# A change to a kernel

A Trainium2 kernel in Tile for eight cores. Each change is traced through the code before it is run; then its result is given, and at the end why.

## The inputs

From the reference program:

~~~python
D_MODEL = 2048
BATCH = 1
SEQ = 512
DEPTH = 2
HEAD_DIM = 128
H_FOX = 6
H_DSA = 6
H_MEM = 4
D_FOX = H_FOX * HEAD_DIM
D_DSA = H_DSA * HEAD_DIM
D_MEMG = H_MEM * HEAD_DIM
D_MIX = D_FOX + D_DSA + D_MEMG
IDX_HEADS = 16
IDX_DIM = 64
INDEX_TOPK = 256
N_MEM = 256
Q_BLOCK = 128
ROPE_THETA = 10000.0
LN_EPS = 1e-5
ALPHA = (2 * DEPTH) ** 0.25
BETA = (8 * DEPTH) ** -0.25
NEG = -1e30
SPLITS = (
    D_FOX, D_FOX, D_FOX, D_FOX, H_FOX,
    D_DSA, D_DSA, D_DSA, D_DSA,
    IDX_HEADS * IDX_DIM, IDX_DIM, IDX_HEADS,
    D_MEMG, D_MEMG,
)
N_IN = sum(SPLITS)
kernel_name = "hybrid_fox_dsa_memory_deepnorm"
_drawn_inputs = setup_float32
def setup_float32(seed: int = 0) -> dict:
    key = jax.random.key(0)
    ks = jax.random.split(key, 8)
    x = jax.random.normal(ks[0], (BATCH, SEQ, D_MODEL), jnp.float32)
    mem = jax.random.normal(ks[1], (BATCH, N_MEM, D_MODEL), jnp.float32)
    w_in = jax.random.normal(ks[2], (DEPTH, D_MODEL, N_IN), jnp.float32) * D_MODEL ** -0.5
    b_forget = 3.0 + 0.5 * jax.random.normal(ks[3], (DEPTH, H_FOX), jnp.float32)
    w_mem_kv = jax.random.normal(ks[4], (DEPTH, D_MODEL, 2 * D_MEMG), jnp.float32) * D_MODEL ** -0.5
    w_out = jax.random.normal(ks[5], (DEPTH, D_MIX, D_MODEL), jnp.float32) * (D_MIX ** -0.5) * BETA
    ln_gain = 1.0 + 0.05 * jax.random.normal(ks[6], (DEPTH, D_MODEL), jnp.float32)
    ln_bias = 0.02 * jax.random.normal(ks[7], (DEPTH, D_MODEL), jnp.float32)
    return {"x": x, "mem": mem, "w_in": w_in, "b_forget": b_forget, "w_mem_kv": w_mem_kv,
            "w_out": w_out, "ln_gain": ln_gain, "ln_bias": ln_bias}
def setup_float32(seed=0):
    import zlib
    import numpy as np
    out = dict(_drawn_inputs(seed))
    spreads = {}
    factors = {'mem': 3.724, 'b_forget': 22.944, 'w_mem_kv': 3.653}
    for name, (base, spread) in spreads.items():
        noise = np.random.default_rng([zlib.crc32(name.encode()), seed]).standard_normal(out[name].shape)
        drawn = base * np.exp(spread * noise) if base else spread * noise
        out[name] = __import__('jax').numpy.asarray(drawn.astype(out[name].dtype))
    for name, factor in factors.items():
        out[name] = (out[name] * factor).astype(out[name].dtype)
    return out
def setup_inputs():
    return {k: jnp.asarray(v).astype(jnp.bfloat16) for k, v in setup_float32(0).items()}
~~~

## The kernel

This version passes the check below.

~~~python
import numpy as np
import ml_dtypes
import concourse.bass as bass
import concourse.tile as tile
from concourse import mybir
BF = mybir.dt.bfloat16
F32 = mybir.dt.float32
ALU = mybir.AluOpType
ACTF = mybir.ActivationFunctionType
AX = mybir.AxisListType
G8 = [list(range(8))]
NEG = -1e30
ALPHA = float((2 * 2) ** 0.25)
EPS = 1e-5
QSCALE = float(128 ** -0.5)
NK = (256, 256, 384, 512)
MSPAN = ((0, 256), (128, 256), (256, 384), (256, 512))
MOFF = (0, 256, 384, 512)
def input_shard_spec():
    return {}
def _tables():
    def tab(half):
        inv = (np.float32(10000.0) ** (-np.arange(half, dtype=np.float32) / np.float32(half))).astype(np.float32)
        ang = np.arange(512, dtype=np.float32)[:, None] * inv[None, :]
        c, s = np.cos(ang).T, np.sin(ang).T
        return np.concatenate([c, c], 0), np.concatenate([s, s], 0)
    c128, s128 = tab(64)
    c64, s64 = tab(32)
    c64, s64 = np.concatenate([c64, c64], 0), np.concatenate([s64, s64], 0)
    pos = np.arange(512)
    caus = np.where(pos[:, None] >= pos[None, :], 0.0, NEG).astype(np.float32)
    per = np.zeros((8, 128, 2432), np.float32)
    own = np.zeros((8, 128, 130), np.float32)
    for r in range(8):
        dsa = 3 <= r < 6
        per[r, :, 256:768] = c128 if dsa else 1.0
        per[r, :, 768:1280] = s128 if dsa else 0.0
        m = np.zeros((128, 4, 512), np.float32)
        if r < 6:
            m[:] = caus.reshape(4, 128, 512).transpose(1, 0, 2)
        else:
            m[:, :, 256:] = NEG
        if r < 3:
            for t in range(2):
                for part in range(3):
                    per[r, 32 * part + 2 * r + t, 2048 + t * 128:2048 + t * 128 + 128] = -1.0
        if dsa:
            per[r, :, 2304:2432] = np.eye(128, dtype=np.float32)
        for b, (m0, m1) in enumerate(MSPAN):
            per[r, :, 1280 + MOFF[b]:1280 + MOFF[b] + m1 - m0] = m[:, b, m0:m1]
        rows = (128 * np.arange(4)[:, None] + 16 * r + np.arange(16)[None, :]).reshape(-1)
        for kh in range(2):
            per[r, 64 * kh:64 * kh + 64, 0:256] = caus[rows, 256 * kh:256 * kh + 256]
        own[r, :, 0:64], own[r, :, 64:128] = c64[:, rows], s64[:, rows]
        own[r, :, 128], own[r, :, 129] = not dsa, QSCALE * (not dsa)
    bf = ml_dtypes.bfloat16
    return per.reshape(1024, -1).astype(bf), own.reshape(1024, 130)
def _consts():
    rm = np.zeros((128, 128), np.float32)
    r64 = np.zeros((128, 128), np.float32)
    for m in range(64):
        rm[m + 64, m] = -1.0
        rm[m, m + 64] = 1.0
    for b in (0, 64):
        for m in range(32):
            r64[b + m + 32, b + m] = -1.0
            r64[b + m, b + m + 32] = 1.0
    e = np.tile(np.eye(64, dtype=np.float32), (2, 1))
    i1 = np.eye(128, dtype=np.float32)
    hi = np.float32(ml_dtypes.bfloat16(1.0 / QSCALE))
    return np.concatenate([i1, rm, r64, -i1, -hi * i1, -(np.float32(1.0 / QSCALE) - hi) * i1, e], 1).astype(ml_dtypes.bfloat16)
def kernel(tc, ins, outs):
    nc = tc.nc
    x, mem, w_in = ins["x"], ins["mem"], ins["w_in"]
    b_f, w_mem, w_out = ins["b_forget"], ins["w_mem_kv"], ins["w_out"]
    ln_g, ln_b = ins["ln_gain"], ins["ln_bias"]
    out = outs[0]
    per_np, own_np = _tables()
    cst_d = nc.inline_tensor(_consts(), name="cst")
    per_d = nc.inline_tensor(per_np, name="per")
    otab_d = nc.inline_tensor(own_np, name="otab")
    pid = nc.sync.partition_id()
    col_off = nc.sync.snap(256 * pid)
    iq_off = nc.sync.snap(6150 + 128 * pid)
    pid128 = nc.sync.snap(128 * pid)
    ge3 = (pid + 5) // 8
    ge6 = (pid + 2) // 8
    q_off = nc.sync.snap(256 * pid + 2310 * ge3 + 3408 * ge6)
    g_off = nc.sync.snap(2304 + 256 * pid + 2310 * ge3 + 1616 * ge6)
    k_off = nc.sync.snap(768 + 256 * pid + 2310 * ge3)
    m_off = nc.sync.snap(256 * (pid % 2))
    pid32 = nc.sync.snap(32 * pid)
    pe_pid = nc.tensor.partition_id()
    dv_row = nc.vector.snap(16 * nc.vector.partition_id())
    pe_x = nc.tensor.snap(((pe_pid + 2) // 8) * 4096)
    with (
        tc.sbuf_pool(name="cst", bufs=1) as cp,
        tc.sbuf_pool(name="wts", bufs=1) as wp,
        tc.sbuf_pool(name="act", bufs=1) as ap,
        tc.sbuf_pool(name="wk2", bufs=2) as wk,
        tc.sbuf_pool(name="wk3", bufs=5) as wk3,
        tc.psum_pool(name="pmm", bufs=3) as pmm,
        tc.psum_pool(name="pss", bufs=2) as pss,
        tc.psum_pool(name="ppt", bufs=2) as ppt,
        tc.psum_pool(name="pms", bufs=1) as pms,
    ):
        dma = nc.sync.dma_start
        def put(cc, dsts, srcs, pat="R p f -> S p R f", sizes=None):
            sems = [T["free"].pop(0) for _ in dsts] if cc is T.get("cc") else cc.sems
            inc = [cc.remote_dma_broadcast_einops(d, s, remote_sem=q, repeat=pat, sizes=sizes) for q, d, s in zip(sems, dsts, srcs)]
            for q, n, d in zip(sems, inc, dsts):
                cc.wait_inc(q, n, acquire=[d])
        def gather(dsts, srcs, pat="R p f -> S p R f", sizes=None):
            with tc.collective(replica_groups=G8, shared_outs=list(dsts), sems=len(dsts)) as cc:
                put(cc, dsts, srcs, pat, sizes)
        def alltoall(dst, src):
            with tc.collective(replica_groups=G8, shared_outs=[dst[:]], sems=1) as cc:
                (rs,) = cc.sems
                inc = cc.remote_dma_broadcast_einops(dst[:], src[:], remote_sem=rs, rearrange="R p S f -> S p R f")
                cc.wait_inc(rs, inc, acquire=[dst[:]])
        def gated(ins_, on):
            if on is not None:
                tc.add_manual_dep(ins_.ins, on.ins.name, mybir.DependencyInfo(mybir.DependencyClass.Sync, mybir.DependencyReason.DATA), reason="dma order")
        vw = lambda a: a.rearrange("(t p) n -> p t n", p=128)
        def load(W, nm, l, on=None):
            wi = w_in[l]
            if nm == "sm":
                t = W[nm] = wp.tile([128, 16, 102], BF, name=f"wsm{l}")
                nc.gpsimd.memset(t[:, :, 80:96], 0.0)
                gated(dma(out=t[:, :, 0:80], in_=vw(w_in[l, :, 7174:7254])), on)
                gated(dma(out=t[:, :, 96:102], in_=vw(w_in[l, :, 3072:3078])), on)
            elif nm == "iq":
                t = W[nm] = wp.tile([128, 16, 128], BF, name=f"wiq{l}")
                gated(dma(out=t[:], in_=vw(w_in[l, :, bass.ds(iq_off, 128)])), on)
            elif nm == "o":
                t = W[nm] = wp.tile([128, 16, 256], BF, name="wo")
                gated(dma(out=t[:], in_=vw(w_out[l, :, bass.ds(col_off, 256)])), on)
            elif nm in "qg":
                t = W[nm] = wp.tile([128, 16, 256], BF, name=f"w{nm}{l}")
                gated(dma(out=t[:], in_=vw(w_in[l, :, bass.ds(q_off if nm == "q" else g_off, 256)])), on)
        def load_kv(W, l, on=None, what="kv"):
            for nm in what:
                W[nm] = wp.tile([128, 16, 256], BF, name=f"w{nm}")
            with tc.If(pid < 6) as cmp:
                for nm in what:
                    d = nm == "v"
                    gated(dma(out=W[nm][:], in_=vw(w_in[l, :, bass.ds(k_off + 768 * d, 256)])), on)
            with cmp.Else():
                for nm in what:
                    d = nm == "v"
                    gated(dma(out=W[nm][:], in_=vw(w_mem[l, :, bass.ds(m_off + 512 * d, 256)])), on)
        cst = cp.tile([128, 832], BF, name="cstt")
        dma(out=cst[:, 0:128], in_=cst_d[:, 0:128])
        xr = cp.tile([128, 4, 256], BF, name="xr")
        xv = x[0, :, bass.ds(col_off, 256)].rearrange("(b p) c -> p b c", p=128)
        for hf in range(2):
            dma(out=xr[:, 2 * hf:2 * hf + 2, :], in_=xv[:, 2 * hf:2 * hf + 2, :])
        ident, rm, r64, nident = (cst[:, i * 128:i * 128 + 128] for i in range(4))
        isq, e2 = cst[:, 512:768], cst[:, 768:832]
        WS = [{}, {}]
        bfc = cp.tile([128, 2], BF, name="bfc")
        otab = cp.tile([128, 130], F32, name="otabt")
        lof = otab[:, 128:130]
        mrow = cp.tile([32, 2048], BF, name="mrow")
        pcs = cp.tile([128, 1280], BF, name="pcs")
        cau2, cost, sint = pcs[:, 0:256], pcs[:, 256:768], pcs[:, 768:1280]
        per = cp.tile([128, 1152], BF, name="pert")
        flg = per[:, 1024:1152]
        gbc = cp.tile([128, 2, 2], BF, name="gbc")
        gbf = cp.tile([128, 2, 2], F32, name="gbf")
        gbr = cp.tile([128, 2, 256], BF, name="gbr")
        def ln_consts(on):
            for i, src in enumerate((ln_g, ln_b)):
                gated(dma(out=gbc[:, i, :], in_=src[0, bass.ds(col_off, 256)].rearrange("(j p) -> p j", p=128)), on)
                gated(dma(out=gbr[:, i, :], in_=src[1:2, bass.ds(col_off, 256)].to_broadcast([128, 256])), on)
        XM = [cp.tile([128, 2, 16, 256], BF, name=f"XM{hf}") for hf in range(2)]
        XF = [t[:].rearrange("p s t f -> p (s t f)") for t in XM]
        nc.gpsimd.memset(XM[1][:, 1], 0.0)
        bff = cp.tile([128, 2], F32, name="bff")
        ones6 = cp.tile([128, 1], F32, name="ones6")
        nc.vector.memset(ones6[:], 1.0)
        mhalf = cp.tile([128, 2], F32, name="mhalf")
        nc.vector.memset(mhalf[:], -0.5)
        qbd = cp.tile([128, 8, 128], BF, name="qbd")
        nc.vector.memset(qbd[:], 0.0)
        csp = cp.tile([128, 512], BF, name="csp")
        nc.vector.memset(csp[:], 0.0)
        smo = cp.tile([128, 64], F32, name="smo")
        nc.vector.memset(smo[:], 0.0)
        T = {}
        ORD = [(j, r) for j in range(2) for r in range(8)]
        fr = slice(64, 70)
        def spread(l, hf, xn):
            pt = [ppt.tile([128, 256], BF, name="xTps", tag="pt") for j in range(2)]
            xo = T["xo", l, hf] = ap.tile([128, 2, 256], BF, name=f"xo{l}{hf}")
            for j in range(2):
                for b in range(2):
                    mm = nc.tensor.transpose(pt[j][:, b * 128:b * 128 + 128], xn[:, b, j * 128:j * 128 + 128], ident)
                if l and j == 0:
                    nc.scalar.activation(out=xo[:, j, :], in_=pt[j][:], func=ACTF.Identity, scale=gbf[:, 0, j:j + 1], bias=gbf[:, 1, j:j + 1])
                elif l:
                    nc.vector.tensor_scalar(out=xo[:, j, :], in0=pt[j][:], scalar1=gbf[:, 0, j:j + 1], scalar2=gbf[:, 1, j:j + 1],
                                            op0=ALU.mult, op1=ALU.add)
                elif j == 0:
                    nc.scalar.copy(xo[:, j, :], pt[j][:])
                else:
                    nc.vector.tensor_copy(xo[:, j, :], pt[j][:])
            return mm
        def send(l, hfs):
            gather([XM[hf][:, 0, j * 8:j * 8 + 8, :] for hf in hfs for j in range(2)], [T["xo", l, hf][:, j, :] for hf in hfs for j in range(2)])
        def mem_T():
            ps = ppt.tile([128, 16, 32], BF, name="mTps", tag="pt")
            for j in range(2):
                for r in range(8):
                    mm = nc.tensor.transpose(ps[:, j * 8 + r, :], mrow[:, (2 * r + j) * 128:(2 * r + j) * 128 + 128], ident[0:32, 0:32])
            mo = ap.tile([128, 16, 32], BF, name="mTo", tag="xo10")
            nc.vector.tensor_copy(mo[:], ps[:])
            return mo, mm
        def mem_send(mo):
            gather([XM[0][:, 1, j * 8:j * 8 + 8, :].rearrange("p t (r f) -> p t r f", f=32) for j in range(2)],
                   [mo[:, j * 8:j * 8 + 8, :] for j in range(2)], "R p t f -> S p t R f")
        def small(l):
            W = WS[l]
            xw = ap.tile([128, 16, 64], BF, name="xw")
            pk = pss.tile([128, 512], F32, name="pk", tag="s")
            wsm = W["sm"]
            for hf in range(2):
                for j in range(2):
                    nc.vector.tensor_copy(xw[:, j * 8:j * 8 + 8, hf * 32:hf * 32 + 32].rearrange("p t (b q) -> p t b q", b=2),
                                          XM[hf][:, 0, j * 8:j * 8 + 8, :].rearrange("p t (b q) -> p t b q", b=2)[:, :, :, bass.ds(dv_row, 16)])
            for n, (j, r) in enumerate(ORD):
                xs = xw[:, j * 8 + r, :]
                mm = nc.tensor.matmul(pk[0:102, 0:64], wsm[:, 2 * r + j, :], xs, start=n == 0, stop=n == 15, skip_group_check=True)
            ikb = ap.tile([64, 64], BF, name="ikb")
            nc.scalar.copy(ikb[:], pk[0:64, 0:64])
            iwb = ap.tile([128, 64], BF, name="iwb")
            nc.scalar.copy(iwb[64:80, :], pk[64:80, 0:64])
            pk2 = pss.tile([128, 512], F32, name="pk2", tag="s")
            nc.tensor.matmul(pk2[0:64, 128:192], r64[0:64, 0:64], ikb[:], start=True, stop=True, skip_group_check=True)
            nc.tensor.matmul(pk2[0:64, 64:80], iwb[64:80, :], ident[64:80, 64:80], start=True, stop=True, skip_group_check=True)
            ika = ap.tile([64, 64], F32, name="ika")
            nc.vector.tensor_tensor(ika[:], pk[0:64, 0:64], otab[0:64, 0:64], op=ALU.mult)
            ikc = ap.tile([64, 64], F32, name="ikc")
            nc.vector.tensor_tensor(ikc[:], pk2[0:64, 128:192], otab[0:64, 64:128], op=ALU.mult)
            nc.vector.tensor_tensor(smo[0:64, :], ika[:], ikc[:], op=ALU.add)
            f6 = slice(96, 102)
            if l == 0:
                gated(nc.vector.tensor_copy(bff[96:102, :], bfc[96:102, :]), mm)
            zf = ap.tile([128, 64], F32, name="zf")
            nc.vector.tensor_scalar(out=zf[f6], in0=pk[f6, 0:64], scalar1=bff[f6, l:l + 1], scalar2=None, op0=ALU.add)
            za = ap.tile([128, 64], F32, name="za")
            nc.scalar.activation(out=za[f6], in_=zf[f6], func=ACTF.Abs)
            nc.scalar.activation(out=za[f6], in_=za[f6], func=ACTF.Exp, scale=-1.0)
            nc.scalar.activation(out=za[f6], in_=za[f6], func=ACTF.Ln, bias=1.0)
            nc.vector.scalar_tensor_tensor(out=smo[fr, :], in0=zf[f6], scalar=0.0, in1=za[f6], op0=ALU.min, op1=ALU.subtract)
            sma = T["sma", l] = ap.tile([128, 8, 64], F32, name="sma")
            gather([sma[:]], [smo[:]])
            wsl = ap.tile([128, 8], F32, name="wsl")
            iwv = pk2[0:64, 64:80].rearrange("p (j t) -> p t j", t=2)
            for t in range(2):
                nc.vector.tensor_copy(wsl[t * 64:t * 64 + 64, :], iwv[:, t])
            wd = T["wd", l] = ap.tile([128, 8, 64], BF, name="wd")
            nc.vector.tensor_tensor(wd[:], e2.unsqueeze(1).to_broadcast([128, 8, 64]), wsl[:].unsqueeze(2).to_broadcast([128, 8, 64]), op=ALU.mult)
        def small_q(l):
            W = WS[l]
            pi = pss.tile([128, 512], F32, name="pi", tag="s")
            for hf in range(2):
                for n, (j, r) in enumerate(ORD):
                    mm = nc.tensor.matmul(pi[:, hf * 256:hf * 256 + 256], W["iq"][:, 2 * r + j, :], XM[hf][:, 0, j * 8 + r, :],
                                          start=hf == 0 and n == 0, stop=n == 15, skip_group_check=True)
            iqs = ap.tile([128, 8, 4, 16], BF, name="iqs")
            nc.scalar.copy(iqs[:], pi[:].rearrange("p (h s f) -> p s h f", h=4, s=8))
            iqr = T["iqr", l] = ap.tile([128, 8, 64], BF, name="iqr")
            alltoall(iqr, iqs[:].rearrange("p s h f -> p s (h f)"))
        def index(l):
            iqr, sma, wd = (T[n, l] for n in ("iqr", "sma", "wd"))
            pri = pss.tile([128, 512], F32, name="prq", tag="s")
            nc.tensor.matmul(pri[:], r64, iqr[:].rearrange("p s f -> p (s f)"), start=True, stop=True)
            c_, s_ = (otab[:, o:o + 64].unsqueeze(1).to_broadcast([128, 8, 64]) for o in (0, 64))
            ia = ap.tile([128, 8, 64], F32, name="ia", tag="ft0")
            nc.vector.tensor_tensor(ia[:], iqr[:], c_, op=ALU.mult)
            ic = ap.tile([128, 8, 64], F32, name="ic", tag="ft1")
            nc.vector.tensor_tensor(ic[:], pri[:].rearrange("p (s f) -> p s f", s=8), s_, op=ALU.mult)
            for t in range(2):
                sl = slice(t * 64, t * 64 + 64)
                nc.vector.tensor_tensor(qbd[sl, :, sl], ia[sl], ic[sl], op=ALU.add)
            ki = ap.tile([128, 4, 8, 16], BF, name="ki")
            kiv = sma[0:64].rearrange("p r (h f) -> p h r f", h=4)
            nc.vector.tensor_copy(ki[0:64], kiv)
            nc.scalar.copy(ki[64:128], kiv)
            kif = ki[:].rearrange("p h r f -> p (h r f)")
            psc = pms.tile([128, 512], F32, name="psc", tag="ms")
            for j in range(8):
                p = (ppt if j % 2 else pss).tile([128, 512], F32, name="pix", tag="pt" if j % 2 else "s")
                nc.tensor.matmul(p[:], qbd[:, j, :], kif, start=True, stop=True)
                rl = wk.tile([128, 512], BF, name="rl")
                if j % 2 == 0:
                    nc.scalar.activation(out=rl[:], in_=p[:], func=ACTF.Relu)
                else:
                    nc.vector.tensor_scalar(out=rl[:], in0=p[:], scalar1=0.0, scalar2=None, op0=ALU.max)
                for kh in range(2):
                    nc.tensor.matmul(psc[kh * 64:kh * 64 + 64, 0:256], wd[:, j, :], rl[:, kh * 256:kh * 256 + 256],
                                     start=j == 0, stop=j == 7, skip_group_check=True)
            sco = T["sco", l] = ap.tile([128, 256], F32, name="sco")
            nc.vector.tensor_tensor(sco[:], psc[:, 0:256], cau2, op=ALU.add)
        def topk(l):
            sco = T["sco", l]
            srt = ap.tile([128, 128], F32, name="srt")
            wrk = ap.tile([128, 256], F32, name="wrk")
            for it in range(16):
                nc.vector.max(out=srt[:, it * 8:it * 8 + 8], in_=sco[:] if it == 0 else wrk[:])
                if it < 15:
                    nc.vector.match_replace(out=wrk[:], in_to_replace=srt[:, it * 8:it * 8 + 8],
                                            in_values=sco[:] if it == 0 else wrk[:], imm_value=-3e38)
            oth = ap.tile([64, 128], F32, name="oth")
            nc.vector.tensor_copy(oth[:], srt[64:128, :])
            mx = ap.tile([64, 128], F32, name="mx")
            nc.vector.tensor_tensor(mx[:], srt[0:64, :], oth[:, ::-1], op=ALU.max)
            thr = ap.tile([128, 1], F32, name="thr")
            thm = ap.tile([64, 1], F32, name="thm")
            nc.vector.tensor_reduce(out=thm[:], in_=mx[:], axis=AX.X, op=ALU.min)
            for kh in range(2):
                nc.vector.tensor_scalar(out=thr[kh * 64:kh * 64 + 64, :], in0=thm[:], scalar1=-1e29, scalar2=None, op0=ALU.max)
            mb = ap.tile([128, 256], BF, name="mb")
            nc.vector.tensor_scalar(out=mb[:], in0=sco[:], scalar1=thr[:], scalar2=NEG, op0=ALU.is_lt, op1=ALU.mult)
            msk = T["msk", l] = ap.tile([128, 8, 256], BF, name="msk")
            gather([msk[:]], [mb[:]], "R (g p) k -> S (R p) g k", sizes={"p": 16})
        def decay(l):
            lf = wk.tile([128, 4, 8, 16], F32, name="lf", tag="fc")
            nc.scalar.copy(lf[fr], T["sma", l][fr].rearrange("p r (h f) -> p h r f", h=4))
            cum = wk.tile([128, 512], F32, name="cum", tag="fa")
            nc.vector.tensor_tensor_scan(out=cum[fr], data0=ones6[fr].to_broadcast([6, 512]), data1=lf[fr].rearrange("p h r f -> p (h r f)"),
                                         initial=0.0, op0=ALU.mult, op1=ALU.add)
            nc.scalar.copy(csp[fr, :], cum[fr])
            res = wk.tile([128, 512], F32, name="res", tag="fc")
            nc.vector.tensor_tensor(res[fr], cum[fr], csp[fr, :], op=ALU.subtract)
            mdb = ap.tile([128, 512], BF, name="mdb")
            nc.scalar.copy(mdb[fr], res[fr])
            nc.scalar.copy(csp[0:6, :], mdb[fr])
            nc.vector.tensor_tensor(res[fr], res[fr], mdb[fr], op=ALU.subtract)
            nc.scalar.copy(csp[32:38, :], res[fr])
        def proj(l, hf, what):
            W = WS[l]
            X = XM[hf]
            tb = lambda t: t[:, 256 * hf:256 * hf + 256].unsqueeze(1).to_broadcast([128, 2, 256])
            v2 = lambda t: t.rearrange("p (h f) -> p h f", h=2)
            def mms(nm, own):
                p = pmm.tile([128, 512], F32, name=f"p{nm}", tag="mm")
                for h in range(2):
                    for n, (j, r) in enumerate(ORD):
                        c = (j * 8 + r) * 256
                        rhs = X[:, 0, j * 8 + r, :] if own else XF[hf][:, c:c + 4352][:, bass.ds(pe_x, 256)]
                        mm = nc.tensor.matmul(p[:, h * 256:h * 256 + 256], W[nm][:, 2 * r + j, h * 128:h * 128 + 128], rhs,
                                              start=h == 0 and n == 0, stop=n == 15, skip_group_check=True)
                        if h == 0 and n == 8:
                            T["on", l, hf, nm] = mm
                        if nm == "g" and hf and (h, n) == ((0, 8), (1, 0))[l]:
                            gated(mm, T["mk", l])
                        if nm == "q" and l and not hf and (h, n) == (1, 12):
                            gated(mm, T["xt", 1])
                return p, mm
            if what == 'q':
                qT = T["q", l, hf] = ap.tile([128, 2, 512], BF, name=f"qT{hf}")
                p, mm = mms("q", True)
                qb = wk.tile([128, 512], BF, name="qb")
                nc.scalar.mul(qb[:], p[:], QSCALE)
                pr_ = pmm.tile([128, 512], F32, name="pqr", tag="mm")
                nc.tensor.matmul(pr_[:], rm, qb[:], start=True, stop=True)
                rb = wk.tile([128, 512], BF, name="rb")
                nc.scalar.copy(rb[:], pr_[:])
                qa = wk.tile([128, 512], BF, name="qa", tag="ba")
                eng = nc.gpsimd if hf else nc.vector
                eng.tensor_tensor(v2(qa[:]), v2(qb[:]), tb(cost), op=ALU.mult)
                eng.tensor_tensor(v2(rb[:]), v2(rb[:]), tb(sint), op=ALU.mult)
                eng.tensor_tensor(qT[:, 0, :], qa[:], rb[:], op=ALU.add)
                for i in range(2):
                    nc.tensor.matmul(p[:], isq[:, i * 128:i * 128 + 128], qb[:], start=False, stop=i == 1, skip_group_check=True)
                nc.scalar.activation(out=qT[:, 1, :], in_=p[:], func=ACTF.Copy, scale=lof[:, 1:2])
            if what == 'g':
                gs = T["g", l, hf] = ap.tile([128, 512], BF, name=f"gs{hf}")
                p, mm = mms("g", True)
                th = wk.tile([128, 512], F32, name="th", tag="fa")
                nc.scalar.activation(out=th[:], in_=p[:], func=ACTF.Tanh, scale=0.5)
                if hf:
                    gf = p
                else:
                    gf = wk.tile([128, 512], F32, name="gf", tag="fc")
                    nc.scalar.copy(gf[:], p[:])
                nc.vector.scalar_tensor_tensor(out=gs[:], in0=th[:], scalar=1.0, in1=gf[:], op0=ALU.add, op1=ALU.mult)
            if what == 'k':
                kT = T["k", l, hf] = ap.tile([128, 512], BF, name=f"kT{hf}")
                p, mm = mms("k", False)
                if l and hf == 0:
                    load(W, "o", l, mm)
                kb = wk.tile([128, 512], BF, name="kb", tag="qb")
                nc.scalar.copy(kb[:], p[:])
                pr_ = pmm.tile([128, 512], F32, name="pkr", tag="mm")
                nc.tensor.matmul(pr_[:], rm, kb[:], start=True, stop=True)
                rb = wk.tile([128, 512], BF, name="rb")
                nc.scalar.copy(rb[:], pr_[:])
                ka = wk.tile([128, 512], BF, name="ka", tag="ba")
                nc.gpsimd.tensor_tensor(v2(ka[:]), v2(kb[:]), tb(cost), op=ALU.mult)
                nc.gpsimd.tensor_tensor(v2(rb[:]), v2(rb[:]), tb(sint), op=ALU.mult)
                nc.gpsimd.tensor_tensor(kT[:], ka[:], rb[:], op=ALU.add)
                if hf == 0:
                    kL = T["kl", l] = ap.tile([128, 512], BF, name="kL")
                    nc.tensor.matmul(p[:], nident, kb[:], start=False, stop=True, skip_group_check=True)
                    nc.scalar.activation(out=kL[:], in_=p[:], func=ACTF.Copy, scale=lof[:, 0:1])
            if what == 'v':
                V = T["v", l, hf] = ap.tile([128, 2, 256], BF, name=f"V{hf}")
                p, mm = mms("v", False)
                vb = wk.tile([128, 512], BF, name="vb", tag="qb")
                nc.scalar.copy(vb[:], p[:])
                pvt = ppt.tile([128, 2, 256], BF, name="pvt", tag="pt")
                for h in range(2):
                    for st in range(2):
                        nc.tensor.transpose(pvt[:, st, h * 128:h * 128 + 128], vb[:, h * 256 + st * 128:h * 256 + st * 128 + 128], ident)
                nc.scalar.copy(V[:], pvt[:])
        def attend(l, hf):
            qT, gs, msk, kL = T["q", l, hf], T["g", l, hf], T["msk", l], T["kl", l]
            yT = ap.tile([128, 512], BF, name=f"yT{hf}")
            for bb in range(2):
                b = 2 * hf + bb
                nk = NK[b]
                nkt = nk // 128
                for h in range(2):
                    rows = slice(h * 256 + bb * 128, h * 256 + bb * 128 + 128)
                    h2 = slice(h * 256, h * 256 + 256)
                    S = (pmm if h else pss).tile([128, 512], F32, name="S", tag="mm" if h else "s")
                    def acc(sl, a, k, first=False, last=False):
                        return nc.tensor.matmul(S[sl], a, k, start=first, stop=last, skip_group_check=True)
                    full = slice(None)
                    acc((full, slice(0, nk)), per[:, 768 + h * 128:896 + h * 128], csp[:, 0:nk], first=True)
                    m0, m1 = MSPAN[b]
                    acc((full, slice(m0, m1)), ident, per[:, MOFF[b]:MOFF[b] + m1 - m0])
                    acc((full, slice(0, 256)), qT[:, 0, rows], T["k", l, 0][:, h2])
                    acc((full, slice(0, 256)), qT[:, 1, rows], T["k", l, 0][:, h2])
                    acc((full, slice(0, 256)), qT[:, 0, rows], kL[:, h2])
                    if hf:
                        acc((full, slice(256, nk)), qT[:, 0, rows], T["k", l, 1][:, h * 256:h * 256 + nk - 256])
                    for kh in range(1 + hf):
                        n = min(256, (b + 1) * 128 - kh * 256)
                        mk = acc((full, slice(kh * 256, kh * 256 + n)), flg, msk[:, kh * 4 + b, 0:n], last=True)
                    if b == 1 and h == 1:
                        T["mk", l] = mk
                    if l == 0 and b == 0 and h == 0:
                        load(WS[1], "g", 1, mk)
                    nm = wk3.tile([128, 1], F32, name="nm")
                    nc.vector.tensor_reduce(out=nm[:], in_=S[:, 0:nk], axis=AX.X, op=ALU.max, negate=True)
                    P = wk3.tile([128, 512], BF, name="P")
                    sm = wk3.tile([128, 1], F32, name="sm")
                    nc.scalar.activation(out=P[:, 0:nk], in_=S[:, 0:nk], func=ACTF.Exp, bias=nm[:], accum_out=sm[:])
                    ri = wk3.tile([128, 1], F32, name="ri")
                    nc.vector.reciprocal(ri[:], sm[:])
                    D = wk3.tile([128, 128], BF, name="D")
                    nc.vector.tensor_scalar(out=D[:], in0=ident, scalar1=ri[:], scalar2=0.5 / ALPHA, op0=ALU.mult, op1=ALU.mult)
                    PT = ppt.tile([128, 4, 128], F32, name="PT", tag="pt")
                    for kt in range(nkt):
                        nc.tensor.matmul(PT[:, kt, :], P[:, kt * 128:kt * 128 + 128], D[:], start=True, stop=True)
                    PTs = wk3.tile([128, 4, 128], BF, name="PTs")
                    nc.scalar.copy(PTs[:, 0:nkt], PT[:, 0:nkt])
                    for kt in range(nkt):
                        nc.tensor.matmul(PT[:, 0, :], T["v", l, kt // 2][:, kt % 2, h * 128:h * 128 + 128], PTs[:, kt, :],
                                         start=kt == 0, stop=kt == nkt - 1, skip_group_check=True)
                    nc.vector.tensor_tensor(yT[:, rows], PT[:, 0, :], gs[:, rows], op=ALU.mult)
            yall = T["y", l, hf] = ap.tile([128, 8, 512], BF, name=f"yall{hf}")
            if hf == 0:
                gather([yall[:]], [yT[:]])
            T["yT", hf] = yT
        def outp(l, hf):
            W, yall, xo = WS[l], T["y", l, hf], T["xo", l, hf]
            z = (pms if hf else pmm).tile([128, 512], F32, name="z", tag="ms" if hf else "mm")
            zb = [z[:, b * 256:b * 256 + 256] for b in range(2)]
            for b in range(2):
                for j in range(2):
                    nc.tensor.matmul(zb[b][:, j * 128:j * 128 + 128], xo[:, j, b * 128:b * 128 + 128], ident,
                                     start=b == 0 and j == 0, stop=False, skip_group_check=True)
            T["z", l, hf] = zb
            for b in range(2):
                for h in range(2):
                    for r in range(8):
                        o = h * 256 + b * 128
                        mm = nc.tensor.matmul(zb[b], yall[:, r, o:o + 128], W["o"][:, 2 * r + h, :],
                                              start=False, stop=h == 1 and r == 7, skip_group_check=True)
                        if hf and l == 0 and b and h == 0 and r == 0:
                            gated(mm, T["xt", 0])
            T["zm"] = mm
        def stats(l, hf, on=None):
            zb = T["z", l, hf]
            st = ap.tile([128, 12], F32, name=f"st{hf}")
            for b in range(2):
                gated(nc.vector.bn_stats(out=st[:, b * 6:b * 6 + 6], in_=zb[b]), on)
            put(T["cc"], [T["sta", l, hf][:]], [st[:]])
        def norm(l, hf):
            zb, sta = T["z", l, hf], T["sta", l, hf]
            mv = ap.tile([128, 2, 2], F32, name=f"mv{hf}")
            for b in range(2):
                agg = nc.vector.bn_aggr(out=mv[:, b, :], in_=sta[:, :, b * 6:b * 6 + 6])
            var = ap.tile([128, 2], F32, name=f"var{hf}")
            nc.vector.tensor_scalar(out=var[:], in0=mv[:, :, 1], scalar1=EPS / (ALPHA * ALPHA), scalar2=None, op0=ALU.add)
            rs = ap.tile([128, 2], F32, name=f"rs{hf}")
            nc.gpsimd.tensor_tensor(rs[:], var[:], mhalf[:], op=ALU.pow)
            if l == 0:
                nmr = ap.tile([128, 2], F32, name=f"nmr{hf}")
                nc.vector.scalar_tensor_tensor(out=nmr[:], in0=mv[:, :, 0], scalar=-1.0, in1=rs[:], op0=ALU.mult, op1=ALU.mult)
                xn = T["xn", hf] = ap.tile([128, 2, 256], BF, name=f"xn{hf}")
                nc.vector.tensor_scalar(out=xn[:, 1, :], in0=zb[1], scalar1=mv[:, 1, 0:1], scalar2=rs[:, 1:2], op0=ALU.subtract, op1=ALU.mult)
                nc.scalar.activation(out=xn[:, 0, :], in_=zb[0], func=ACTF.Identity, scale=rs[:, 0:1], bias=nmr[:, 0:1])
                return
            fin = T["fin", hf]
            fo = ap.tile([128, 2, 256], BF, name=f"fo{hf}", tag=f"xn{hf}")
            t = ap.tile([128, 2, 256], F32, name=f"ft{hf}", tag=f"ft{hf}")
            for b in range(2):
                nc.vector.scalar_tensor_tensor(out=t[:, b, :], in0=zb[b], scalar=mv[:, b, 0:1], in1=gbr[:, 0, :], op0=ALU.subtract, op1=ALU.mult)
            for b in range(2):
                nc.vector.scalar_tensor_tensor(out=fo[:, b, :], in0=t[:, b, :], scalar=rs[:, b:b + 1], in1=gbr[:, 1, :], op0=ALU.mult, op1=ALU.add)
            put(T["cc"], [fin[:, b] for b in range(2)], [fo[:, b, :] for b in range(2)])
        def store(hf, on=None):
            for b in range(2):
                r0 = (2 * hf + b) * 128
                gated(nc.sync.dma_start(out=out[0, r0:r0 + 128, :], in_=T["fin", hf][:, b].rearrange("p r c -> p (r c)")), on if b else None)
        with tc.block(schedule_with_timeline_sim=True):
            load(WS[0], "q", 0)
            spread(0, 0, xr[:, 0:2, :])
            mm = spread(0, 1, xr[:, 2:4, :])
            send(0, (0, 1))
            gated(dma(out=mrow[:], in_=mem[0, bass.ds(pid32, 32), :]), mm)
            gated(dma(out=cst[:, 128:832], in_=cst_d[:, 128:832]), mm)
            load(WS[0], "iq", 0, mm)
            load(WS[0], "sm", 0, mm)
            gated(dma(out=bfc[96:102, :], in_=b_f.rearrange("l h -> h l")), mm)
            gated(dma(out=otab[:], in_=otab_d[bass.ds(pid128, 128), :]), mm)
            gated(dma(out=pcs[:], in_=per_d[bass.ds(pid128, 128), 0:1280]), mm)
            proj(0, 0, "q")
            mo, mm = mem_T()
            load(WS[0], "g", 0, mm)
            for l in range(2):
                if l == 0:
                    small_q(l)
                    small(l)
                    mem_send(mo)
                    proj(0, 1, "q")
                else:
                    small(l)
                    small_q(l)
                    proj(l, 0, "q")
                    load_kv(WS[1], 1, T["on", 1, 0, "q"], "k")
                    proj(l, 0, "g")
                    load_kv(WS[1], 1, T["on", 1, 0, "g"], "v")
                index(l)
                topk(l)
                if l == 0:
                    proj(l, 0, "g")
                    on = T["on", 0, 0, "g"]
                    load_kv(WS[0], 0, on)
                    gated(dma(out=per[:], in_=per_d[bass.ds(pid128, 128), 1280:2432]), on)
                    load(WS[0], "o", 0, on)
                    for nm in ("sm", "iq", "q"):
                        load(WS[1], nm, 1, on)
                    ln_consts(on)
                decay(l)
                for w, hf in (("k", 0), ("v", 0)) if l == 0 else (("k", 0), ("v", 0), ("q", 1)):
                    proj(l, hf, w)
                for w in "kv":
                    proj(l, 1, w)
                attend(l, 0)
                proj(l, 1, "g")
                attend(l, 1)
                for hf in range(2):
                    T["sta", l, hf] = ap.tile([128, 8, 12], F32, name=f"sta{hf}")
                    if l:
                        T["fin", hf] = wp.tile([128, 2, 8, 256], BF, name=f"fin{hf}", tag=("wq0", "wg0")[hf])
                y1 = T["y", l, 1]
                if l == 0:
                    nxt = [[XM[hf][:, 0, j * 8:j * 8 + 8, :] for j in range(2)] for hf in range(2)]
                else:
                    nxt = [[T["fin", hf][:, b] for b in range(2)] for hf in range(2)]
                with tc.collective(replica_groups=G8, shared_outs=[y1[:], T["sta", l, 0][:], T["sta", l, 1][:], *nxt[0], *nxt[1]], sems=7) as cc:
                    T["cc"], T["free"] = cc, list(cc.sems)
                    put(cc, [y1[:]], [T["yT", 1][:]])
                    outp(l, 0)
                    stats(l, 0)
                    if l == 0:
                        gated(nc.vector.tensor_copy(gbf[:], gbc[:]), T["mk", 0])
                    norm(l, 0)
                    if l == 0:
                        T["xt", 0] = spread(1, 0, T["xn", 0])
                        put(cc, nxt[0], [T["xo", 1, 0][:, j, :] for j in range(2)])
                    outp(l, 1)
                    stats(l, 1)
                    if l:
                        store(0, T["zm"])
                    norm(l, 1)
                    if l == 0:
                        T["xt", 1] = spread(1, 1, T["xn", 1])
                        put(cc, nxt[1], [T["xo", 1, 1][:, j, :] for j in range(2)])
                    T["cc"] = None
                if l:
                    store(1)
~~~

## The check

Each version is built for the chip and then run in the instruction-level simulator with its race detector on. The run must end, and the outputs must be finite and agree with the reference within bounds. A version can fail by a data race, a semaphore race, a deadlock, NaN or inf, wrong values, a read of memory that it has not written, or a refusal by the build. The simulator fills memory that was never written with NaN and refuses most reads of bytes that still belong to an earlier tile. Tile gives a tile its slot at its first write; tiles of one tag take their slots in the order in which the code first writes them, while other ready work may be reordered; a deadlock over slots is found when the kernel is built. The race detector takes semaphore waits and drains, with what follows from them, as order. Queue order serves between TensorE's matmuls and transposes, except in the row-tile case below; on another engine it does not order a compute instruction's write after an earlier compute instruction's read, whatever the distance. It also counts as data races, when nothing orders them, two engines on one PSUM bank and 32-partition quadrant, reads included; two matmuls from different row tiles of one tiling mode into one bank and quadrant; and two Pool instructions in which different Q7 cores both read or both write the same 16 partitions, the cores being counted from each operand's start partition. A wait on an engine's compute instruction covers its earlier compute instructions. Most reads of SBUF or PSUM bytes last written under another tensor's name are refused, padding included.

## Change 1, to the kernel above

~~~diff
--- before.py
+++ after.py
@@ -3,6 +3,7 @@
 import concourse.bass as bass
 import concourse.tile as tile
 from concourse import mybir
+from concourse.replica_groups import get_cc_xor_peer_info
 BF = mybir.dt.bfloat16
 F32 = mybir.dt.float32
 ALU = mybir.AluOpType
@@ -508,17 +509,58 @@
                 nc.scalar.activation(out=xn[:, 0, :], in_=zb[0], func=ACTF.Identity, scale=rs[:, 0:1], bias=nmr[:, 0:1])
                 return
             fin = T["fin", hf]
-            fo = ap.tile([128, 2, 256], BF, name=f"fo{hf}", tag=f"xn{hf}")
+            fo = fin[:, 0]
             t = ap.tile([128, 2, 256], F32, name=f"ft{hf}", tag=f"ft{hf}")
             for b in range(2):
                 nc.vector.scalar_tensor_tensor(out=t[:, b, :], in0=zb[b], scalar=mv[:, b, 0:1], in1=gbr[:, 0, :], op0=ALU.subtract, op1=ALU.mult)
             for b in range(2):
                 nc.vector.scalar_tensor_tensor(out=fo[:, b, :], in0=t[:, b, :], scalar=rs[:, b:b + 1], in1=gbr[:, 1, :], op0=ALU.mult, op1=ALU.add)
-            put(T["cc"], [fin[:, b] for b in range(2)], [fo[:, b, :] for b in range(2)])
+            cc, sem = T["cc"], T["free"].pop(0)
+            for arm in tc.SwitchCoreId([mybir.EngineType.Pool], n=128):
+                r = arm.logical % 8
+                if r:
+                    to = get_cc_xor_peer_info(arm.logical, r)
+                    cc.remote_dma(fin[:, r], fin[:, 0], remote_sem=sem, pid=to.peer_pid, routing_id=to.peer_routing_id, dma_engine_mask=to.peer_dma_mask)
+                else:
+                    inc = sum(bin(get_cc_xor_peer_info(arm.logical + q, q).peer_dma_mask).count("1") for q in range(1, 8))
+                    cc.wait_inc(sem, inc, acquire=[fin[:]])
         def store(hf, on=None):
-            for b in range(2):
-                r0 = (2 * hf + b) * 128
-                gated(nc.sync.dma_start(out=out[0, r0:r0 + 128, :], in_=T["fin", hf][:, b].rearrange("p r c -> p (r c)")), on if b else None)
+            with tc.If(pid == 0):
+                for b in range(2):
+                    r0 = (2 * hf + b) * 128
+                    gated(nc.sync.dma_start(out=out[0, r0:r0 + 128, :].rearrange("p (r c) -> p r c", r=8), in_=T["fin", hf][:, :, b, :]), on if b else None)
+        def finish(l):
+            for hf in range(2):
+                T["sta", l, hf] = ap.tile([128, 8, 12], F32, name=f"sta{hf}")
+                if l:
+                    T["fin", hf] = wp.tile([128, 8, 2, 256], BF, name=f"fin{hf}", tag=("wq0", "wg0")[hf])
+            y1 = T["y", l, 1]
+            if l == 0:
+                nxt = [[XM[hf][:, 0, j * 8:j * 8 + 8, :] for j in range(2)] for hf in range(2)]
+            else:
+                nxt = [[T["fin", hf][:]] for hf in range(2)]
+            with tc.collective(replica_groups=G8, shared_outs=[y1[:], T["sta", l, 0][:], T["sta", l, 1][:], *nxt[0], *nxt[1]], sems=3 + len(nxt[0]) * 2) as cc:
+                T["cc"], T["free"] = cc, list(cc.sems)
+                put(cc, [y1[:]], [T["yT", 1][:]])
+                outp(l, 0)
+                stats(l, 0)
+                if l == 0:
+                    gated(nc.vector.tensor_copy(gbf[:], gbc[:]), T["mk", 0])
+                norm(l, 0)
+                if l == 0:
+                    T["xt", 0] = spread(1, 0, T["xn", 0])
+                    put(cc, nxt[0], [T["xo", 1, 0][:, j, :] for j in range(2)])
+                outp(l, 1)
+                stats(l, 1)
+                if l:
+                    store(0, T["zm"])
+                norm(l, 1)
+                if l == 0:
+                    T["xt", 1] = spread(1, 1, T["xn", 1])
+                    put(cc, nxt[1], [T["xo", 1, 1][:, j, :] for j in range(2)])
+                T["cc"] = None
+            if l:
+                store(1)
         with tc.block(schedule_with_timeline_sim=True):
             load(WS[0], "q", 0)
             spread(0, 0, xr[:, 0:2, :])
@@ -566,34 +608,6 @@
                 attend(l, 0)
                 proj(l, 1, "g")
                 attend(l, 1)
-                for hf in range(2):
-                    T["sta", l, hf] = ap.tile([128, 8, 12], F32, name=f"sta{hf}")
-                    if l:
-                        T["fin", hf] = wp.tile([128, 2, 8, 256], BF, name=f"fin{hf}", tag=("wq0", "wg0")[hf])
-                y1 = T["y", l, 1]
                 if l == 0:
-                    nxt = [[XM[hf][:, 0, j * 8:j * 8 + 8, :] for j in range(2)] for hf in range(2)]
-                else:
-                    nxt = [[T["fin", hf][:, b] for b in range(2)] for hf in range(2)]
-                with tc.collective(replica_groups=G8, shared_outs=[y1[:], T["sta", l, 0][:], T["sta", l, 1][:], *nxt[0], *nxt[1]], sems=7) as cc:
-                    T["cc"], T["free"] = cc, list(cc.sems)
-                    put(cc, [y1[:]], [T["yT", 1][:]])
-                    outp(l, 0)
-                    stats(l, 0)
-                    if l == 0:
-                        gated(nc.vector.tensor_copy(gbf[:], gbc[:]), T["mk", 0])
-                    norm(l, 0)
-                    if l == 0:
-                        T["xt", 0] = spread(1, 0, T["xn", 0])
-                        put(cc, nxt[0], [T["xo", 1, 0][:, j, :] for j in range(2)])
-                    outp(l, 1)
-                    stats(l, 1)
-                    if l:
-                        store(0, T["zm"])
-                    norm(l, 1)
-                    if l == 0:
-                        T["xt", 1] = spread(1, 1, T["xn", 1])
-                        put(cc, nxt[1], [T["xo", 1, 1][:, j, :] for j in range(2)])
-                    T["cc"] = None
-                if l:
-                    store(1)
+                    finish(0)
+        finish(1)
~~~

### Trace

1. The hunks in order.
- Import: `get_cc_xor_peer_info`, evaluated at build time.
- `norm`, l=1: `fo` becomes `fin[:, 0]`, so tag `xn{hf}` has no second tile. The broadcast `put` becomes a `SwitchCoreId` on Pool with 128 arms, using one semaphore.
- `store`: wrapped in `tc.If(pid == 0)`, with a new view of `out` and `fin`.
- `finish(l)`: the old tail as a function; `fin` is now [128, 8, 2, 256], `nxt` for l=1 is the whole `fin`, and `sems=3 + len(nxt[0]) * 2`.
- Loop: `finish(0)` inside the block, `finish(1)` after the block closes.

2. Space and tag. Old `fin` was 2·8·256 = 4096 elements of BF, 8192 bytes per partition. New `fin` is 8·2·256 = 4096, also 8192. The tags `wq0` and `wg0` hold weight tiles of 16·256 = 4096 elements, so the slots do not grow. Tag `xn{hf}` keeps the l=0 tile of 2·256 elements. Nothing is added.

3. Do the semaphores suffice? For l=0, `len(nxt[0])` is 2, giving 7. The pops are 1 for y1, 1 for stats 0, 2 for nxt[0], 1 for stats 1 and 2 for nxt[1], which makes 7. For l=1, `len(nxt[0])` is 1, giving 5: 1 for y1, 1 for stats 0, 1 in `norm(1,0)`, 1 for stats 1 and 1 in `norm(1,1)`. Both counts are exact, and `T["free"]` never pops from an empty list. All cores pop in the same build, so `sem` names the same index everywhere.

4. Who sends to whom? An arm with logical id L runs on core L. Core 3: r = 3, peer `get_cc_xor_peer_info(3, 3)`, and 3 xor 3 = 0, so it writes core 0's `fin[:, 3]` from its own `fin[:, 0]`. Core 1: 1 xor 1 = 0, slot 1. Core 7: 7 xor 7 = 0, slot 7. An arm with L = 11 has r = 3 and 11 xor 3 = 8, the first core of its group of eight. Core 0 takes the else arm, sends nothing, and keeps its own columns in slot 0. Thus core 0 ends with slot r holding core r's columns 256r to 256r+255, seven senders in seven disjoint slots.

5. Can the wait be met by too few, or never? Core 0 sums the set bits of the mask of `get_cc_xor_peer_info(0 + q, q)` for q = 1 to 7. Those are the same calls the senders use: sender q calls with (q, q). If each engine in the mask contributes one increment, the sum is exactly the total. The Trainium skill states that each participating engine's last descriptor is a strongly ordered +1 to the semaphore, landing after that engine's data, and that only the full count shows that everything landed. A count of the set bits fits that. How `remote_dma` itself counts is not printed. With this count, the wait needs every one of the seven sends, so no partial set satisfies it. One semaphore serves several transfers in flight, yet it is waited on only once for the total, so mixing does no harm. hf=0 and hf=1 use different semaphores.

6. Do the senders' sources hold data? The two final `scalar_tensor_tensor` write `fo[:, 0, :]` and `fo[:, 1, :]`, which are `fin[:, 0, 0, :]` and `fin[:, 0, 1, :]`. `remote_dma(..., fin[:, r], fin[:, 0])` comes after and names `fin[:, 0]`, so Tile sees a read after write under the same tile and supplies the wait. The shapes match: [128, 2, 256] each. The output is BF in SBUF on VectorE, legal, and the in0 operands are still PSUM `zb` and SBUF `t`, as before.

7. May the local write to `fin[:, 0]` collide with an incoming write? On core 0 the incoming slots are 1 to 7, and slot 0 is local only. On the other cores nothing arrives. The local write to a tile listed in `shared_outs` comes inside the collective, where the old weights in that slot must already be free. The wq0 readers are `proj(0, ., "q")` and the wg0 readers `proj(0, ., "g")`, long done. `shared_outs` still lists the whole of `fin`, so a peer cannot write before core 0's slot is announced. No pair without order is visible.

8. Core 0's Pool now waits inside the arm for hf=0. Can that hang? The peers' sends for hf=0 need `T["sta", 1, 0]` from all cores, core 0 included. Core 0's `stats(1, 0)` put was issued before `norm(1, 0)`. Peers need nothing later from core 0 to reach their first send: the y1 put also precedes it. After the wait, core 0 goes on to `stats(1, 1)`, which the peers wait for in `norm(1, 1)` only after their hf=0 sends in program order. The wait graph has no cycle. The peers' arm has no `wait_inc`, and their end is covered by Tile's final drain.

9. Does `store` read what was landed? `wait_inc(sem, inc, acquire=[fin[:]])` covers all eight slots on core 0 and stands before the store in code. Under `tc.If(pid == 0)` the DMA reads `fin[:, :, b, :]`, [128, 8, 256], against `out[...]` split as `p (r c) -> p r c` with r=8, c=256. Column 256r+c goes to slot r, which is right by step 4. Rows are r0 = 0, 128, 256, 384. On cores 1 to 7 the store is skipped, so their slots 1 to 7, never written, are never read. `out` is written by core 0 only, where it was written by all. Whether the check reads any other core's output is not printed. `pid` is the register already used by `tc.If(pid < 6)`, and `gated` with a dependency from outside an If occurs in `load_kv` too.

10. Does leaving the block break a dependency? `finish(1)` uses `WS[1]["o"]`, `T["y", 1, 0]`, `T["yT", 1]` and `T["xo", 1, .]`, all written earlier under their own names. The manual dependencies on `T["mk", 0]` and `T["xt", 0]` run only at l=0; for l=1 only `T["zm"]`, made in `finish(1)` itself, is used. `T["zm"]` is the last `outp(1, 1)` matmul and precedes `store(0)`. The names resolve: `finish` is defined after `store`, and `outp`, `stats` and `norm` precede it. Work outside a block already exists at the kernel's head.

11. PSUM: `z` for hf=0 in `pmm` and for hf=1 in `pms` are untouched, as are their readers. The XBAR hazard between transposes and remote writes does not arise, since no DMA transposes are issued.

12. Weighing. No certain fault was found. The riskiest new access is core 0's read of `fin` slots 1 to 7, closed by `cc.wait_inc(sem, inc, acquire=[fin[:]])` with a sum built from the senders' own masks. The remaining doubts are the builder's acceptance of an acquire in one arm only, the increment of `remote_dma`, and outputs left unwritten on the other seven cores. The forecast is a pass.

Verdict before the run: it passes the check (chance of passing: 66 in 100).

### Result

The version passed the check.

## Why change 1 passed

A near version read memory that it had not written, or went out of bounds:

~~~text
concourse.bass_interp.WorkerFailure: Worker process crashed during simulation: 2 (exit code 1), 4 (exit code 1), 5 (exit code 1), 6 (exit code 1), 7 (exit code 1)
Worker 2 raised RuntimeError: Attempt to read data for sbuf tensor fin0_1959 (id: 286) accessed memory that's potentially conflicting with
- wq0_155 (line 140, id: 24)
(The other workers' errors are in this exception's `raised`, and on stderr.)
~~~

From that version to this one:

~~~diff
--- before.py
+++ after.py
@@ -526,7 +526,8 @@
                     cc.wait_inc(sem, inc, acquire=[fin[:]])
         def store(hf, on=None):
-            for b in range(2):
-                r0 = (2 * hf + b) * 128
-                gated(nc.sync.dma_start(out=out[0, r0:r0 + 128, :].rearrange("p (r c) -> p r c", r=8), in_=T["fin", hf][:, :, b, :]), on if b else None)
+            with tc.If(pid == 0):
+                for b in range(2):
+                    r0 = (2 * hf + b) * 128
+                    gated(nc.sync.dma_start(out=out[0, r0:r0 + 128, :].rearrange("p (r c) -> p r c", r=8), in_=T["fin", hf][:, :, b, :]), on if b else None)
         def finish(l):
             for hf in range(2):
~~~

The new tail leaves the whole result on core 0 alone. Cores 1 to 7 write only their own slot, `fin[:, 0]`, and push it to core 0's `fin[:, r]`; nothing arrives in their slots 1 to 7. `fin0` takes over the bytes of tag `wq0`, so those slots still hold the old weights there.

The place to break is `store`, which reads `fin[:, :, b, :]`, all eight slots. The line that keeps it right is `with tc.If(pid == 0):`. The near version differs in the shown lines only by lacking it. Its message names a read of `fin0_1959` conflicting with `wq0_155`, on worker 2; workers 4, 5, 6 and 7 crashed too. Worker 1, which is core 0, is not listed; why 3 and 8 are not is not shown. The deciding rule comes from the check: most reads of SBUF or PSUM bytes last written under another tensor's name are refused.

On core 0, `cc.wait_inc(sem, inc, acquire=[fin[:]])` only declares the seven peers' count, and later reads of `fin` wait for it. The store after the arms therefore waits for the largest total over the arms, core 0's `inc`. Slot 0 is core 0's own write. In the kernel before the change every core received every slot, which made its ungated store sound.

On a chip. No chip run of this version is shown, and a pass in the simulator leaves that open.

The trace in hindsight. The forecast was right. Step 9 decided it: the store is skipped on cores 1 to 7, so their unwritten slots are never read, and on core 0 the acquire covers all eight.

Step 8 is false in "Core 0's Pool now waits inside the arm for hf=0": `wait_inc` without `block_collective=True` executes nothing there and holds no engine; later accesses to `fin` wait. Its conclusion, no hang, stands. Its "Tile's final drain" was a guess; every announced count is awaited at the kernel's end.

The pass settles the doubts of step 12 for the simulator: the acquire in one arm is accepted, the mask sum matches the increments, and output left unwritten on seven cores is tolerated.

To carry over. When an all-to-all broadcast becomes a gather to one core, check that every later read of the gathered slots runs only on that core, since on the others the reused slot keeps the earlier tile's bytes.
